# A change to a kernel

A Trainium2 kernel in Tile. Each change is traced through the code before it is run; then its result is given, and at the end why.

## The inputs

From the reference program:

~~~python
D_MODEL = 1024
BATCH = 1
SEQ = 256
DEPTH = 4
CTX_LEN = 256
GRID_W = 64
N_MIXERS = 3
N_DA = (DEPTH + 2) // 3
N_SW = (DEPTH + 1) // 3
N_SSD = DEPTH // 3
N_MOD = 6
NORM_EPS = 1e-6
ROPE_THETA = 10000.0
NEG_INF = -1e30
DA_HEADS = 8
DA_HEAD_DIM = 64
DA_WIDTH = 2 * DA_HEADS * DA_HEAD_DIM
DA_SCALE = DA_HEAD_DIM ** -0.5
DA_Q_BLOCK = 128
SW_HEADS = 16
SW_KV_HEADS = 4
SW_GROUP = SW_HEADS // SW_KV_HEADS
SW_HEAD_DIM = 64
SW_Q_WIDTH = SW_HEADS * SW_HEAD_DIM
SW_KV_WIDTH = SW_KV_HEADS * SW_HEAD_DIM
SW_WINDOW = 128
SW_BLOCK = 128
SW_SCALE = SW_HEAD_DIM ** -0.5
SSD_INNER = 2 * D_MODEL
SSD_HEAD_DIM = 64
SSD_HEADS = SSD_INNER // SSD_HEAD_DIM
SSD_GROUPS = 4
SSD_HPG = SSD_HEADS // SSD_GROUPS
SSD_STATE = 128
SSD_CONV = 5
SSD_CHUNK = 128
SSD_BC = SSD_GROUPS * SSD_STATE
SSD_CONV_CH = SSD_INNER + 2 * SSD_BC
SSD_IN = SSD_INNER + SSD_CONV_CH + 2 * SSD_HEADS
FFN_HIDDEN = -(-8 * D_MODEL // (3 * 256)) * 256
kernel_name = 'hybrid_interleaved_diffusion_trunk'
def setup_inputs(seed: int = 0) -> dict:
    key = jax.random.key(seed)
    ks = jax.random.split(key, 24)
    def nrm(k, shape, scale):
        return jax.random.normal(k, shape, jnp.float32) * scale
    D = D_MODEL
    dt0 = jnp.exp(jax.random.uniform(ks[20], (N_SSD, 2, SSD_HEADS), jnp.float32,
                                     minval=math.log(1e-3), maxval=math.log(1e-1)))
    return {
        'x': nrm(ks[0], (BATCH, SEQ, D), 1.0),
        'c': nrm(ks[1], (BATCH, D), 1.0),
        'ctx': nrm(ks[2], (BATCH, CTX_LEN, D), 1.0),
        'c_ctx': nrm(ks[3], (D,), 1.0),
        'ada_w': nrm(ks[4], (DEPTH, D, N_MOD * D), 0.5 * D ** -0.5),
        'ada_b': nrm(ks[5], (DEPTH, N_MOD * D), 0.02),
        'norm_g': 1.0 + nrm(ks[6], (DEPTH, 4, D), 0.05),
        'ffn_w_in': nrm(ks[7], (DEPTH, D, 2 * FFN_HIDDEN), D ** -0.5),
        'ffn_w_out': nrm(ks[8], (DEPTH, FFN_HIDDEN, D), FFN_HIDDEN ** -0.5),
        'da_w_qkv': nrm(ks[9], (N_DA, D, 3 * DA_WIDTH), D ** -0.5),
        'da_w_o': nrm(ks[10], (N_DA, DA_WIDTH, D), DA_WIDTH ** -0.5),
        'da_lambda': nrm(ks[11], (N_DA, 4, DA_HEAD_DIM), 0.1),
        'da_subln': 1.0 + nrm(ks[12], (N_DA, 2 * DA_HEAD_DIM), 0.05),
        'sw_w_qkv': nrm(ks[13], (N_SW, D, SW_Q_WIDTH + 2 * SW_KV_WIDTH), D ** -0.5),
        'sw_w_o': nrm(ks[14], (N_SW, SW_Q_WIDTH, D), SW_Q_WIDTH ** -0.5),
        'sw_sink': nrm(ks[15], (N_SW, SW_HEADS), 0.5),
        'ssd_w_in': nrm(ks[16], (N_SSD, D, SSD_IN), D ** -0.5),
        'ssd_conv_w': nrm(ks[17], (N_SSD, SSD_CONV, SSD_CONV_CH), SSD_CONV ** -0.5),
        'ssd_conv_b': nrm(ks[18], (N_SSD, SSD_CONV_CH), 0.02),
        'ssd_a_log': jnp.log(jax.random.uniform(ks[19], (N_SSD, 2, SSD_HEADS), jnp.float32, minval=1.0, maxval=16.0)),
        'ssd_dt_bias': dt0 + jnp.log(-jnp.expm1(-dt0)),
        'ssd_d_skip': 1.0 + nrm(ks[21], (N_SSD, SSD_HEADS), 0.1),
        'ssd_norm': 1.0 + nrm(ks[22], (N_SSD, SSD_INNER), 0.05),
        'ssd_w_out': nrm(ks[23], (N_SSD, SSD_INNER, D), SSD_INNER ** -0.5),
    }
def setup_inputs(seed=0):
    import zlib
    import numpy as np
    out = dict(_drawn_inputs(seed))
    spreads = {}
    factors = {'sw_sink': 8.0, 'ssd_conv_b': 7.923, 'ssd_d_skip': 8.0, 'ssd_norm': 4.151}
    for name, (base, spread) in spreads.items():
        noise = np.random.default_rng([zlib.crc32(name.encode()), seed]).standard_normal(out[name].shape)
        drawn = base * np.exp(spread * noise) if base else spread * noise
        out[name] = __import__('jax').numpy.asarray(drawn.astype(out[name].dtype))
    for name, factor in factors.items():
        out[name] = (out[name] * factor).astype(out[name].dtype)
    return out
~~~

## The kernel

This version passes the check below. Parts that the changes do not touch are left out, as marked.

~~~python
import itertools
import math
from contextlib import ExitStack, nullcontext
import numpy as np
import concourse.bass as bass
import concourse.tile as tile
from concourse import mybir
F32 = mybir.dt.float32
F32R = mybir.dt.float32r
I32 = mybir.dt.int32
AF = mybir.ActivationFunctionType
AL = mybir.AluOpType
AX = mybir.AxisListType
P = 128
D = 1024
KD = D // P
NT = 512
HALF = 256
# ... lines 19 to 24 left out
def f32(ap):
    return ap.bitcast(F32)
# ... lines 27 to 79 left out
def host_inputs(x, c, ctx, c_ctx, ada_w, ada_b, norm_g, ffn_w_in, ffn_w_out, da_w_qkv, da_w_o, da_lambda, da_subln, sw_w_qkv, sw_w_o, sw_sink,
# ... lines 81 to 98 left out
    a["fout0"] = np.stack([block_rows(ffn_w_out[i][: 2 * P], 2, 512)[0] for i in range(DEPTH)])
    a["fout1"] = np.stack([block_rows(ffn_w_out[i][2 * P :], 4, 256) for i in range(DEPTH)])
    for k, v in CONST_ARR.items():
        a["cst_" + k] = v
    nd = da_w_qkv.shape[0]
    a["daqk"] = np.stack(
# ... lines 105 to 109 left out
    a["dav"] = np.stack([pack_cols(da_w_qkv[j][:, 2 * D :], 256) for j in range(nd)])
    a["dao"] = np.stack([pack_cols(da_w_o[j], P) for j in range(nd)])
# ... lines 112 to 114 left out
    a["swqk"] = pack_cols(np.concatenate([sw[:, D : D + 256], q], axis=1), P)
    a["swv"] = pack_cols(sw[:, D + 256 :], 256)
    a["swo"] = pack_cols(so.reshape(4, 4, 64, D).transpose(1, 0, 2, 3).reshape(D, D), P)
    a["sink"] = np.ascontiguousarray(np.broadcast_to(sw_sink[0].reshape(1, 16), (P, 16)))
    w = ssd_w_in[0]
    z, xs, bm, cm, dt = np.split(w, [2 * D, 4 * D, 4 * D + 512, 4 * D + 1024], axis=1)
    cols = []
    for g in range(4):
        r, n = slice(512 * g, 512 * (g + 1)), slice(P * g, P * (g + 1))
        cols += [bm[:, n], cm[:, n], xs[:, r], z[:, r]]
    a["ssi"] = pack_cols(np.concatenate(cols, axis=1), P)
# ... lines 126 to 129 left out
    a["ssdtp"] = np.ascontiguousarray(np.stack([ssd_dt_bias[0].reshape(64), ssd_a_log[0].reshape(64)], axis=1))
    a["ssng"] = np.ascontiguousarray(
        np.stack([fm(ssd_norm[0]), fm(np.repeat(ssd_d_skip[0], 64))], axis=1)
# ... lines 133 to 138 left out
class Trunk:
# ... lines 140 to 148 left out
    ENG_GATE = ENG_SSQ = ENG_YO = 'vector'
    ENG_CD = 'gpsimd'
    ENG_MADD = 'vector'
    ACTTAP = 0
    SUMO = 7
    SUMH = (4, 2, 1)
    SUMOX = 6
    SUMHX = (4, 2)
# ... lines 157 to 171 stand in the diff
        self.tc, self.nc, self.ins, self.outs = tc, tc.nc, ins, outs
        self.layers = layers
        self.ctx = ctx
        pool = lambda n, **k: ctx.enter_context(tc.tile_pool(name=n, bufs=1, **k))
        self.main = pool("main")
        self.ps = pool("ps", space=bass.MemoryType.PSUM)
        self.dram = pool("dram", space=bass.MemoryType.DRAM)
        self.hs = None
        self.uid = 0
        self.poolw = set()
        self.wq, self.wloaded, self.wpos = [], {}, 0
        self.adaq = []
        self.adapend = []
    def t(self, shape, tag, bufs=1, dt=F32, pool=None):
        self.uid += 1
        return (pool or self.main).tile(list(shape), dt, tag=tag, name=f"{tag}_{self.uid}", bufs=bufs)
    def early(self):
        return self.tc.high_priority(self.EVP) if self.EVP else nullcontext()
    def psum(self, tag, w=512):
        self.uid += 1
        bufs = self.PSB[tag]
        return self.ps.tile([P, w], F32, tag=tag, name=f"{tag}_{self.uid}", bufs=bufs)
    def spec(self, key, ap, kc, w):
        if key[0] == "fin" and key[2] < self.POOLN or key[0] in ("daqk", "swqk") and len(self.wq) - self.mix0 < self.POOLM:
            self.poolw.add(len(self.wq))
        if key[0] == "ssi" and (len(self.wq) - self.mix0) % 10 in self.POOLS:
            self.poolw.add(len(self.wq))
        self.wq.append((key, ap, kc, w))
    def load_w(self, n):
        key, ap, kc, w = self.wq[n]
        nc = self.nc
        raw = self.t([P, kc, w], "wr", self.WR)
        h = self.t([P, kc, w], "wh", self.WB, F32R)
        l = self.t([P, kc, w], "wl", self.WB, F32R)
        nc.sync.dma_start(out=raw, in_=ap.rearrange("p (k n) -> p k n", k=kc))
        nc.scalar.activation(h, raw, AF.Copy)
        eng = nc.gpsimd if n in self.poolw or self.POOLCONV and n % self.POOLCONV == 0 else nc.vector
        eng.tensor_tensor(out=l, in0=raw, in1=f32(h), op=AL.subtract)
        self.wloaded[n] = W(h, l, kc, w)
    def next_w(self, key):
        n = self.wpos
        self.wpos += 1
        assert self.wq[n][0] == key, (self.wq[n][0], key)
        for m in range(n, min(len(self.wq), n + 1 + self.LOOK)):
            if m not in self.wloaded:
                self.load_w(m)
        if n % self.ADA_EVERY == 0:
            self.ada_step()
        return self.wloaded.pop(n) if m != n else self.wloaded[n]
    def lin(self, out, parts, c, ah, al, s):
        mm = self.nc.tensor.matmul
        a, b = s
        todo = [(wt, kw, ka) for wt, ks in parts for kw, ka in enumerate(ks)]
        for j, (wt, kw, ka) in enumerate(todo):
            wh = wt.h[:, kw, c * P : (c + 1) * P]
            wl = wt.l[:, kw, c * P : (c + 1) * P]
            mm(out, wh, ah[ka][:, a:b], start=j == 0, stop=False)
            mm(out, wh, al[ka][:, a:b], start=False, stop=False)
            mm(out, wl, ah[ka][:, a:b], start=False, stop=j == len(todo) - 1)
# ... lines 231 to 233 left out
    def ada_part(self, i, s, q):
        nc = self.nc
        if q == 0:
            self.adaps = self.psum("ad")
        for t in range(4 * q, 4 * q + 4):
            raw = self.t([P, 2, 512], "wr", self.WR)
            nc.sync.dma_start(out=raw, in_=self.ins["adaw"][i, s, t].rearrange("p (b n) -> p b n", b=2))
            k = t // 2
            for b in range(2):
                g = 64 * (t % 2) + 32 * b
                nc.tensor.matmul(
                    self.adaps[g : g + 32, :], self.act[:, k, :], raw[:, b, :], start=k == 0, stop=k == KD - 1,
                    skip_group_check=True, tile_position=(0, g),
                )
        if q == 3:
            ev = self.t([P, 512], "adaev", 1)
            nc.scalar.activation(ev, self.adaps, AF.Copy)
            self.adapend.append((i, s, ev))
    def ada_finish(self):
        nc = self.nc
        tt = nc.vector.tensor_tensor
# ... lines 255 to 259 left out
        for j in (2 * s, 2 * s + 1):
            m = self.m[i][j]
            bias = self.adab[:, i, 8 * j : 8 * j + 8].rearrange("p (q f) -> p q f", q=2)
# ... lines 263 to 267 left out
            if n is not None:
                if j in (1, 4):
                    nc.vector.tensor_scalar(out=m, in0=m, scalar1=1.0, scalar2=None, op0=AL.add)
                tt(out=m, in0=m, in1=self.ng[:, i, n, :].unsqueeze(2).to_broadcast([P, KD, 2]), op=AL.mult)
    def ada_step(self):
        if self.adapend:
            self.ada_finish()
        if self.adaq:
            self.ada_part(*self.adaq.pop(0))
    def ada_flush(self, i, j):
        upto = (i, j // 2)
        while self.adaq and self.adaq[0][:2] <= upto:
            self.ada_part(*self.adaq.pop(0))
        while self.adapend and self.adapend[0][:2] <= upto:
            self.ada_finish()
    def rsqrt(self, y, x, n):
        nc = self.nc
        tt, ts = nc.vector.tensor_tensor, nc.vector.tensor_scalar
        xh = self.t([P, n], f"rs_xh{n}", 2)
        a = self.t([P, n], f"rs_a{n}", 2)
        ts(out=y.bitcast(I32), in0=x.bitcast(I32), scalar1=-0.5, scalar2=1597463007.0, op0=AL.mult, op1=AL.add)
        ts(out=xh, in0=x, scalar1=-0.5, scalar2=None, op0=AL.mult)
        for _ in range(3):
            tt(out=a, in0=y, in1=y, op=AL.mult)
            tt(out=a, in0=a, in1=xh, op=AL.mult)
            nc.vector.scalar_tensor_tensor(out=y, in0=a, scalar=1.5, in1=y, op0=AL.add, op1=AL.mult)
    def stat(self, groups, div=D):
        nc = self.nc
        n = len(groups)
        ps = self.psum("sm")
        for j, chunks in enumerate(groups):
            for t in range(2):
                c = 2 * j + t
                for k, q in enumerate(chunks):
# ... lines 302 to 307 left out
        nc.vector.tensor_scalar(out=x, in0=ps[:, : 2 * n], scalar1=1.0 / div, scalar2=EPS, op0=AL.mult, op1=AL.add)
        self.rsqrt(y, x, 2 * n)
        r = self.psum("sm")
# ... lines 311 to 313 left out
    def gated(self, f, src, gate, s):
        nc = self.nc
        a, b = STREAMS[s]
        si = 0 if s == "c" else 1
        if f % 4 == 0:
            self.sq = self.t([P, 4, HALF], "sq", 2)
            self.sqs = [] if f == 0 else self.sqs
        q = self.sq[:, f % 4, :]
        nc.scalar.activation(q, src, AF.Square)
        nc.scalar.activation(self.o[f][:, a:b], src, AF.Identity, scale=gate[:, f, si : si + 1])
        if 0 < f <= (self.SUMO if self.hidden else self.SUMOX):
            getattr(nc, self.ENG_OACC).tensor_tensor(out=self.sqs[0], in0=self.sqs[0], in1=q, op=AL.add)
        else:
            self.sqs.append(q)
    def wide(self, t, k0, n, s):
        a, b = STREAMS[s]
        return t[:, k0 : k0 + n, a:b]
# ... lines 331 to 373 stand in the diff
        self.oall = self.t([P, KD, NT], "o")
        cut = lambda t: [t[:, k, :] for k in range(KD)]
        self.u = cut(self.uhall), cut(self.ulall)
        self.o = cut(self.oall)
    def ffn_specs(self, i):
        def fin(p):
            for j in range(sum(IN_PARTS[:p]), sum(IN_PARTS[: p + 1])):
                for x in range(2):
                    self.spec(("fin", i, j, x), self.ins["fin"][i, j, x], KD, P)
        def fout(p):
            for t in range(2 if p == 0 else 4):
                if p == 0:
                    self.spec(("fout", i, p, t), self.ins["fout0"][i, t], 2, 512)
                else:
                    self.spec(("fout", i, p, t), self.ins["fout1"][i, p - 1, t], 4, 256)
# ... lines 389 to 396 left out
    def ffn(self, i, u, streams, pool, gate, after):
# ... lines 398 to 401 left out
        def unit(j, wg, wu, s):
            a, b = s
            w = b - a
            pg, pu = self.psum("mm"), self.psum("sc")
            self.lin(pg[:, :w], [(wg, range(KD))], 0, u[0], u[1], s)
            self.lin(pu[:, :w], [(wu, range(KD))], 0, u[0], u[1], s)
            sg = self.t([P, NT], "sg", 2, pool=pool)
            hd = self.t([P, NT], "hd", 2, pool=pool)
            with self.early():
                nc.scalar.activation(sg[:, :w], pg[:, :w], AF.Silu)
                nc.vector.tensor_tensor(out=hd[:, :w], in0=pu[:, :w], in1=sg[:, :w], op=AL.mult)
            hh, hl = hid[j]
            nc.scalar.activation(hh[:, a:b], hd[:, :w], AF.Copy)
            nc.vector.tensor_tensor(out=hl[:, a:b], in0=hd[:, :w], in1=f32(hh[:, a:b]), op=AL.subtract)
        def fin(js, order):
            ws = []
            for j in js:
                hid[j] = tuple(self.t([P, NT], "hid", HID_TILES, F32R, pool=pool) for _ in range(2))
                ws.append((j, self.next_w(("fin", i, j, 0)), self.next_w(("fin", i, j, 1))))
# ... lines 421 to 427 left out
        def out(ps, blocks, c, s):
            ah = {k: hid[k][0] for _, kk in blocks for k in kk}
            al = {k: hid[k][1] for _, kk in blocks for k in kk}
            self.lin(ps, blocks, c, ah, al, s)
        def fout(p):
            a, b = full
            f = 0
            for t in range(2 if p == 0 else 4):
                wt = self.next_w(("fout", i, p, t))
                for c in range(wt.w // P):
                    ps = self.psum("mm")
                    out(ps[:, : b - a], [(wt, ks(p))], c, full)
                    if p == 0:
                        nc.scalar.activation(o[f][:, a:b], ps[:, : b - a], AF.Copy)
                    else:
                        nc.vector.tensor_tensor(out=o[f][:, a:b], in0=ps[:, : b - a], in1=o[f][:, a:b], op=AL.add)
# ... lines 444 to 452 left out
        self.ada_flush(i, 5)
        wa = [self.next_w(("fout", i, n - 2, t)) for t in range(4)]
        wb = [self.next_w(("fout", i, n - 1, t)) for t in range(4)]
        for s in streams:
            a, b = STREAMS[s]
            for t in range(4):
                for c in range(2):
                    f = 2 * t + c
                    ps = self.psum("mm")
                    out(ps[:, :HALF], [(wa[t], ks(n - 2)), (wb[t], ks(n - 1))], c, (a, b))
# ... lines 463 to 469 stand in the diff
        nc.scalar.activation(t, src, AF.Copy, scale=scale)
        rot = self.psum("sm")
        nc.tensor.matmul(rot[:, :HALF], self.cst["rot"], t, start=True, stop=True)
# ... lines 473 to 496 stand in the diff
        mm = nc.tensor.matmul
        for tt in range(a // P, b // P):
            ps = self.psum("mm")
            tk = slice(tt * P, (tt + 1) * P)
            for k in range(KD):
                wt, kw = wv[k // 4], k % 4
                mm(ps[:, :HALF], u[0][k][:, tk], wt.h[:, kw, :], start=k == 0, stop=False)
                mm(ps[:, :HALF], u[1][k][:, tk], wt.h[:, kw, :], start=False, stop=False)
                mm(ps[:, :HALF], u[0][k][:, tk], wt.l[:, kw, :], start=False, stop=k == KD - 1)
# ... lines 506 to 512 stand in the diff
        mm(out, lh, rl, start=False, stop=False)
        mm(out, ll, rh, start=False, stop=last)
    def h_spill(self):
        nc = self.nc
        if self.hs is None:
            self.hs = self.dram.tile([P, KD, NT], F32, name="hspill")
        for x, y in (STREAMS["c"], STREAMS["l"]):
            nc.sync.dma_start(out=self.hs[:, :, x:y], in_=self.hall[:, :, x:y])
        return self.t([P, KD * NT], "h")
    def h_reload(self):
        self.h_new()
        for x, y in (STREAMS["c"], STREAMS["l"]):
            self.nc.sync.dma_start(out=self.hall[:, :, x:y], in_=self.hs[:, :, x:y])
    def carve(self, scr, *sizes):
# ... lines 527 to 530 left out
        assert off <= KD * NT
        return out
    def att_split(self, a, uo, ks, streams):
        nc = self.nc
        for s in streams:
            x, y = STREAMS[s]
            for k in ks:
                nc.scalar.activation(uo[0][k][:, x:y], a[k][:, x:y], AF.Copy)
                nc.vector.tensor_tensor(
                    out=uo[1][k][:, x:y], in0=a[k][:, x:y], in1=f32(uo[0][k][:, x:y]), op=AL.subtract
                )
    def att_out(self, key, uo, streams, gate, after):
        ws = [self.next_w((key, f)) for f in range(KD)]
        for s in streams:
            x, y = STREAMS[s]
            for f in range(KD):
                ps = self.psum("mm")
# ... lines 548 to 550 left out
    def da_specs(self, i):
        j = i // 3
        for g in range(4):
            for c in range(4):
                self.spec(("daqk", i, g, (c + 2) % 4), self.ins["daqk"][j, 4 * g + (c + 2) % 4], KD, P)
            for c in range(2):
                self.spec(("dav", i, g, c), self.ins["dav"][j, g, :, 1024 * c : 1024 * (c + 1)], 4, 256)
        for f in range(KD):
            self.spec((("dao", i), f), self.ins["dao"][j, f], KD, P)
    def da_lambda(self, i):
# ... lines 561 to 564 left out
        nc.sync.dma_start(out=lp, in_=self.ins["lam"][:, j])
# ... lines 566 to 571 left out
        nc.vector.tensor_tensor(out=neg, in0=sm[:, 1:2], in1=sm[:, 0:1], op=AL.subtract)
        nc.vector.tensor_scalar(out=neg, in0=neg, scalar1=-lam_init, scalar2=None, op0=AL.add)
        g = self.t([P, 1], "sublng", 1)
        sl = self.t([P, 1], "sublnr", 1)
        nc.sync.dma_start(out=sl, in_=self.ins["subln"][:, j : j + 1])
        nc.vector.tensor_scalar(out=g, in0=sl, scalar1=1.0 - lam_init, scalar2=None, op0=AL.mult)
        return neg, g
    def da_head(self, hq, q, k, v, s, neg, pt4, pool):
        nc = self.nc
        a, b = STREAMS[s]
        nk = NT if s == "l" else HALF
        wth = self.t([P, 4, HALF], "wth", 1, F32R, pool=pool)
        wtl = self.t([P, 4, HALF], "wtl", 1, F32R, pool=pool)
        for qt in range(2):
            tk = slice(a + qt * P, a + (qt + 1) * P)
# ... lines 587 to 596 stand in the diff
                pt.append(p)
            nc.vector.reciprocal(out=sm, in_=sm)
            nc.vector.tensor_tensor(out=sm[:, 1:2], in0=sm[:, 1:2], in1=neg, op=AL.mult)
            p0, p1 = pt[0][:, :nk], pt[1][:, :nk]
            nc.vector.tensor_scalar(out=p0, in0=p0, scalar1=sm[:, 0:1], scalar2=None, op0=AL.mult)
            nc.vector.scalar_tensor_tensor(out=p0, in0=p1, scalar=sm[:, 1:2], in1=p0, op0=AL.mult, op1=AL.add)
            tp = self.psum("sm")
            for kt in range(nk // P):
                nc.tensor.transpose(tp[:, kt * P : (kt + 1) * P], p0[:, kt * P : (kt + 1) * P], self.cst["ident"])
            src = tp[:, :nk].rearrange("p (k q) -> p k q", q=P)
            dh = wth[:, : nk // P, qt * P : (qt + 1) * P]
            dl = wtl[:, : nk // P, qt * P : (qt + 1) * P]
            nc.scalar.activation(dh, src, AF.Copy)
            nc.vector.tensor_tensor(out=dl, in0=src, in1=f32(dh), op=AL.subtract)
        ps = self.psum("sm")
        hc = slice(hq * P, (hq + 1) * P)
        n = nk // P
        for kt in range(n):
            self.mm3(
                ps[:, :HALF], v[0][:, kt, hc], v[1][:, kt, hc], wth[:, kt, :], wtl[:, kt, :],
                first=kt == 0, last=kt == n - 1,
            )
        return ps
    def da_mixer(self, i, u, streams, pool, gate, after):
        nc = self.nc
        neg, gs = self.da_lambda(i)
        scr = self.h_spill()
        pts = self.carve(scr, NT, NT, NT, NT)
        pt4 = itertools.cycle(pts)
# ... lines 626 to 633 stand in the diff
                wq = [self.next_w(("daqk", i, g, c)) for c in range(2)]
# ... lines 635 to 650 stand in the diff
                uo = self.u
                self.att_split(on, uo, range(6), streams)
            for s in streams:
                x, y = STREAMS[s]
                os_, sq = [], []
                sqg = self.t([P, 4, HALF], "sq", 2)
                for hq in range(2):
                    ps = self.da_head(hq, q[hq], k[hq], v, s, neg, pt4, pool)
                    oc = on[2 * g + hq][:, x:y]
                    nc.scalar.activation(oc, ps[:, :HALF], AF.Copy)
                    sqt = sqg[:, hq, :]
                    nc.scalar.activation(sqt, oc, AF.Square)
                    os_.append(oc)
                    sq.append(sqt)
                for oc, rb in zip(os_, self.stat([[q] for q in sq], 128)):
# ... lines 666 to 669 left out
        self.ada_flush(i, 2)
        self.att_out(("dao", i), uo, streams, gate, after)
    def sw_specs(self, i):
        for c in range(4):
            self.spec(("swqk", i, c), self.ins["swqk"][c], KD, P)
        for c in range(2):
            self.spec(("swv", i, c), self.ins["swv"][0, :, 1024 * c : 1024 * (c + 1)], 4, 256)
        for c in range(4, 10):
# ... lines 678 to 684 stand in the diff
        wt = self.t([P, 4, HALF], "swt", 2, pool=pool)
        mx = self.t([P, 2], "mx", 3)
        sm = self.t([P, 2], "sm", 3)
        es = self.t([P, 2], "es", 3)
        pt = []
# ... lines 690 to 696 stand in the diff
            nc.vector.tensor_reduce(out=mx[:, qt : qt + 1], in_=ps[:, :nk], axis=AX.X, op=AL.max, negate=True)
            nc.vector.tensor_tensor(
                out=mx[:, qt : qt + 1], in0=mx[:, qt : qt + 1], in1=nsink[:, head : head + 1], op=AL.min
            )
            p = next(pt4)
            nc.scalar.activation(p[:, :nk], ps[:, :nk], AF.Exp, bias=mx[:, qt : qt + 1], accum_out=sm[:, qt : qt + 1])
            pt.append(p)
        nc.scalar.activation(es, mx, AF.Exp, bias=sink[:, head : head + 1])
        nc.vector.tensor_tensor(out=sm, in0=sm, in1=es, op=AL.add)
        nc.vector.reciprocal(out=sm, in_=sm)
        for qt in range(2):
            p = pt[qt]
            nc.vector.tensor_scalar(out=p[:, :nk], in0=p[:, :nk], scalar1=sm[:, qt : qt + 1], scalar2=None, op0=AL.mult)
            tp = self.psum("sm")
            for kt in range(nk // P):
                nc.tensor.transpose(tp[:, kt * P : (kt + 1) * P], p[:, kt * P : (kt + 1) * P], self.cst["ident"])
            nc.scalar.activation(
                wt[:, : nk // P, qt * P : (qt + 1) * P], tp[:, :nk].rearrange("p (k q) -> p k q", q=P), AF.Copy
            )
        return wt
    def sw_mixer(self, i, u, streams, pool, gate, after):
        nc = self.nc
        sink = self.t([P, 16], "sink")
        nsink = self.t([P, 16], "nsink")
        nc.sync.dma_start(out=sink, in_=self.ins["sink"])
        nc.vector.tensor_scalar(out=nsink, in0=sink, scalar1=-1.0, scalar2=None, op0=AL.mult)
        scr = self.h_spill()
# ... lines 724 to 745 stand in the diff
            for s in streams:
                a, b = STREAMS[s]
                n = 4 if s == "l" else 2
                for c in range(2):
                    ps = self.psum("sm")
# ... lines 751 to 757 stand in the diff
                                start=kt == 0, stop=kt == n - 1, tile_position=(0, 64 * hr), skip_group_check=True,
                            )
                    nc.scalar.activation(o[2 * g + c][:, a:b], ps[:, :HALF], AF.Copy)
                if g == 3:
                    self.att_split(o, uo, (6, 7), s)
        self.h_reload()
        self.ada_flush(i, 2)
        self.att_out(("swo", i), uo, streams, gate, after)
    def ssd_specs(self, i):
        self.spec(("ssdt", i), self.ins["ssdt"], KD, 64)
        for g in range(4):
            for n in (6, 7, 8, 9, 0, 1, 2, 3, 4, 5) if g == 0 else range(10):
                self.spec(("ssi", i, g, n), self.ins["ssi"][10 * g + n], KD, P)
        for g in range(4):
            for t in range(4):
                self.spec(("sso", i, g, t), self.ins["sso"][g, t], 4, 256)
    def conv_silu(self, ps, ci, dst, s, pool):
# ... lines 775 to 779 left out
        nc.scalar.activation(
            xp[:, s0:s1, 2 : 2 + HALF], ps[:, : ns * HALF].rearrange("p (s t) -> p s t", s=ns), AF.Copy
# ... lines 782 to 785 left out
        nc.scalar.activation(
            acc, xp[:, s0:s1, 0:HALF], AF.Identity, scale=tap(0), bias=self.cbt[:, ci : ci + 1]
        )
        if self.ACTTAP:
            tm = self.t([P, 2, HALF], "cw", 5, pool=pool)[:, :ns]
            nc.scalar.activation(tm, xp[:, s0:s1, 4 : 4 + HALF], AF.Copy, scale=tap(4))
            nc.gpsimd.tensor_tensor(out=acc, in0=acc, in1=tm, op=AL.add)
        for j in range(1, 5 - self.ACTTAP):
            nc.vector.scalar_tensor_tensor(
                out=acc, in0=xp[:, s0:s1, j : j + HALF], scalar=tap(j), in1=acc, op0=AL.mult, op1=AL.add
# ... lines 796 to 798 left out
        nc.vector.scalar_tensor_tensor(
            out=dst[:, a:b].rearrange("p (s t) -> p s t", s=ns), in0=th, scalar=1.0, in1=acc, op0=AL.add, op1=AL.mult
        )
    def ssd_params(self, pool):
# ... lines 803 to 807 left out
        for t, n in ((self.cwt, "sscw"), (self.cbt, "sscb"), (self.dtp, "ssdtp"), (self.sng, "ssng")):
            nc.gpsimd.dma_start(out=t, in_=self.ins[n])
# ... lines 810 to 820 left out
    def ssd_dt(self, ps, pool):
        nc = self.nc
        tt, ts, stt = nc.vector.tensor_tensor, nc.vector.tensor_scalar, nc.vector.scalar_tensor_tensor
# ... lines 824 to 827 left out
        nc.scalar.activation(e, e, AF.Exp, scale=-1.0)
# ... lines 829 to 831 left out
        tt(out=e, in0=e, in1=q, op=AL.mult)
        tt(out=q, in0=e, in1=e, op=AL.mult)
# ... lines 834 to 841 left out
        for src, dst in ((v, self.dtt), (e, at)):
# ... lines 843 to 858 left out
        tt(out=self.wst, in0=totv, in1=self.acs, op=AL.subtract)
        nc.scalar.activation(self.wst, self.wst, AF.Exp)
        tt(out=self.wst, in0=self.wst, in1=self.dtt, op=AL.mult)
# ... lines 862 to 871 left out
        tt(out=self.rows[64:], in0=rows[64:], in1=f32(self.rows[64:]), op=AL.subtract)
    def ssd_core(self, g, hf, bc, xf, sc, pool):
        nc = self.nc
        tt, ts, stt = nc.vector.tensor_tensor, nc.vector.tensor_scalar, nc.vector.scalar_tensor_tensor
        bfm, cfm = bc
        ident = self.cst["ident"]
        h0 = 8 * g + 4 * hf
# ... lines 879 to 975 left out
    def ssd_mixer(self, i, u, streams, pool, mgate, after):
# ... lines 977 to 979 left out
        sc = dict(zip(("btok", "cbu", "cbl", "xtok", "st"), self.carve(scr, NT, NT, NT, 2 * NT, 3 * NT)))
# ... lines 981 to 1006 left out
        for g in range(4):
# ... lines 1008 to 1010 left out
            dst = bc + xg
            ci = [16 + g, 20 + g] + [4 * g + n for n in range(4)]
            sq = self.t([P, 4, HALF], "sq", 2)
# ... lines 1014 to 1050 left out
            for n in range(4, 6):
                chunk(nw(n), dst[n], ci[n], "b")
# ... lines 1053 to 1057 left out
            self.ssd_core(g, 1, bc, xg[2:], sc, pool)
# ... lines 1059 to 1065 left out
        def load_y(g, j):
            for n in range(4):
                y = self.t([P, NT], "cw", 5, pool=pool)
                nc.sync.dma_start(out=y, in_=ys[4 * g + n])
                nc.scalar.activation(yh[4 * j + n], y, AF.Copy)
                nc.vector.tensor_tensor(out=yl[4 * j + n], in0=y, in1=f32(yh[4 * j + n]), op=AL.subtract)
        for g in range(2):
            load_y(g, g)
            for t in range(4):
                wt = self.next_w(("sso", i, g, t))
                for c in range(2):
                    f = 2 * t + c
                    ps = self.psum("mm")
                    self.lin(ps, [(wt, range(4 * g, 4 * g + 4))], c, yh, yl, STREAMS["b"])
                    if g == 0:
                        nc.scalar.activation(o[f], ps, AF.Copy)
                    else:
                        nc.vector.tensor_tensor(out=o[f], in0=ps, in1=o[f], op=AL.add)
        for g in (2, 3):
            load_y(g, g - 2)
        self.ada_flush(i, 2)
        wa = [self.next_w(("sso", i, 2, t)) for t in range(4)]
        wb = [self.next_w(("sso", i, 3, t)) for t in range(4)]
        for s in streams:
            a, b = STREAMS[s]
            for t in range(4):
                for c in range(2):
                    f = 2 * t + c
                    ps = self.psum("mm")
                    self.lin(ps[:, :HALF], [(wa[t], range(0, 4)), (wb[t], range(4, 8))], c, yh, yl, (a, b))
                    nc.vector.tensor_tensor(out=o[f][:, a:b], in0=ps[:, :HALF], in1=o[f][:, a:b], op=AL.add)
                    self.gated(f, o[f][:, a:b], mgate, s)
            after(s)
    def setup(self):
        nc, ins = self.nc, self.ins
        cv = self.t([P, KD, 2], "cv")
        self.adab = self.t([P, DEPTH, 48], "adab")
        self.ng = self.t([P, DEPTH, 4, KD], "ng")
        nc.sync.dma_start(out=cv, in_=ins["cv"])
        self.cst = {}
        self.consts("base", self.main)
        self.act = self.t([P, KD, 32], "act")
        nc.vector.memset(self.act, 0.0)
        nc.scalar.activation(self.act[:, :, 0:2], cv, AF.Silu)
        self.m = {}
# ... lines 1111 to 1122 stand in the diff
            off += w
    def h_new(self):
        self.hall = self.t([P, KD, NT], "h")
        self.h = [self.hall[:, k, :] for k in range(KD)]
    def run(self):
        self.setup()
        for i, mix, ff in self.layers:
            self.mix0 = len(self.wq)
            if mix:
                getattr(self, ("da_specs", "sw_specs", "ssd_specs")[i % 3])(i)
            if ff:
# ... lines 1134 to 1146 stand in the diff
            self.hidden = len(streams) == 2
            nxt = self.layers[n + 1][0] if n + 1 < len(self.layers) else None
            if mix:
                with self.tc.tile_pool(name=f"mix{i}", bufs=1) as pool:
                    def after(s):
                        self.residual(s)
                        self.ada_flush(i, 4)
                        self.prenorm(m[3], m[4], s)
                    self.consts("ssd" if i % 3 == 2 else "att", pool)
                    getattr(self, ("da_mixer", "sw_mixer", "ssd_mixer")[i % 3])(i, u, streams, pool, m[2], after)
            if nxt is not None:
                self.ada_begin(nxt)
            if ff:
                with self.tc.tile_pool(name=f"ffn{i}", bufs=1) as pool:
                    def after2(s):
                        self.residual(s)
                        if nxt is not None:
                            self.ada_flush(nxt, 1)
                            self.prenorm(self.m[nxt][0], self.m[nxt][1], s)
# ... lines 1166 to 1171 left out
    def store(self, s):
        x, y = STREAMS[s]
        if self.outs["out"].shape[2] == HALF:
# ... lines 1175 to 1177 left out
        for k in range(KD):
            self.nc.sync.dma_start(out=self.outs["out"][:, k, x - z : y - z], in_=self.h[k][:, x:y])
def build(tc, ins, outs, layers=tuple((i, True, True) for i in range(DEPTH))):
    with ExitStack() as ctx:
        Trunk(ctx, tc, ins, outs, layers).run()
def kernel(**inputs):
# ... lines 1184 to 1187 left out
    ins = {
        k[3:]: nc.dram_tensor(k, v.shape, mybir.dt.from_np(v.dtype), kind="ExternalInput").ap()
        for k, v in arrays.items()
    }
    outs = {"out": nc.dram_tensor("out_0_dram", (P, KD, HALF), F32, kind="ExternalOutput").ap()}
    with tile.TileContext(nc) as tc:
        build(tc, ins, outs)
# ... lines 1195 to 1197 left out
~~~

## The check

Each version is built for the chip and then run in the instruction-level simulator with its race detector on. The run must end, and the outputs must be finite and agree with the reference within bounds. A version can fail by a data race, a semaphore race, a deadlock, NaN or inf, wrong values, a read of memory that it has not written, or a refusal by the build. The simulator fills memory that was never written with NaN and refuses most reads of bytes that still belong to an earlier tile. Tile gives a tile its slot at its first write; tiles of one tag take their slots in the order in which the code first writes them, while other ready work may be reordered; a deadlock over slots is found when the kernel is built.

## Change 1, to the kernel above

~~~diff
--- before.py
+++ after.py
@@ -157,15 +157,23 @@
     RW = 4
     SW = 4
     UW = 1
-    UMODE = 8
+    UWS = 2
+    HLATE = 3
+    UMODES = (0, 1, 2, 3)
+    FIRST = {'c': (0, 1, 2), 'l': (3, 4, 5)}
     HPOOL = ()
+    HPOOLX = (0, 4)
+    RWX = 2
+    SWX = 2
     POOLN = 0
     POOLM = 0
     POOLS = ()
     EVP = 0
     POOLCONV = 1
-    QK = 8
-    SWQK = 8
+    QL = 2
+    SWQ = 4
+    PAIR = 1
+    ENG_STACK = 'sync'
     VT = 2
     PSB = {"mm": 3, "sc": 2, "sm": 2, "ad": 1}
     def __init__(self, ctx, tc, ins, outs, layers):
@@ -331,43 +339,43 @@
     def residual(self, s):
         nc = self.nc
         (r,) = self.stat([self.sqs])
-        n = self.RW
+        n, pool = (self.RW, self.HPOOL) if self.hidden else (self.RWX, self.HPOOLX)
         for j in range(0, KD, n):
             o, h = self.wide(self.oall, j, n, s), self.wide(self.hall, j, n, s)
             nc.vector.tensor_tensor(out=o, in0=o, in1=r.unsqueeze(1).to_broadcast([P, n, HALF]), op=AL.mult)
-            getattr(nc, "gpsimd" if j in self.HPOOL else "vector").tensor_tensor(out=h, in0=h, in1=o, op=AL.add)
-    def prenorm(self, shift, scale, s):
-        nc = self.nc
-        si = 0 if s == "c" else 1
+            getattr(nc, "gpsimd" if j in pool else "vector").tensor_tensor(out=h, in0=h, in1=o, op=AL.add)
+    def normed(self, s, n):
+        nc = self.nc
         sq = [self.t([P, 4, HALF], "sq", 2) for _ in range(2)]
-        n = self.SW
-        for j in range(0, KD, n):
-            nc.scalar.activation(sq[j // 4][:, j % 4 : j % 4 + n, :], self.wide(self.hall, j, n, s), AF.Square)
+        w, sums = (self.SW, self.SUMH) if self.hidden else (self.SWX, self.SUMHX)
+        for j in range(0, KD, w):
+            nc.scalar.activation(sq[j // 4][:, j % 4 : j % 4 + w, :], self.wide(self.hall, j, w, s), AF.Square)
         cut = [q[:, k, :] for q in sq for k in range(4)]
-        for n in self.SUMH if self.hidden else self.SUMHX:
-            x = sq[1] if n == 4 else sq[0][:, n:]
-            nc.vector.tensor_tensor(out=sq[0][:, :n], in0=sq[0][:, :n], in1=x[:, :n], op=AL.add)
-            cut = cut[:n]
+        for c in sums:
+            x = sq[1] if c == 4 else sq[0][:, c:]
+            nc.vector.tensor_tensor(out=sq[0][:, :c], in0=sq[0][:, :c], in1=x[:, :c], op=AL.add)
+            cut = cut[:c]
         (r,) = self.stat([cut])
-        n = self.UW
         for j in range(0, KD, n):
             o, h = self.wide(self.oall, j, n, s), self.wide(self.hall, j, n, s)
-            uh, ul = self.wide(self.uhall, j, n, s), self.wide(self.ulall, j, n, s)
             nc.vector.tensor_tensor(out=o, in0=h, in1=r.unsqueeze(1).to_broadcast([P, n, HALF]), op=AL.mult)
-            if j < self.UMODE:
-                for k in range(n):
-                    nc.scalar.activation(
-                        o[:, k], o[:, k], AF.Identity, scale=scale[:, j + k, si : si + 1], bias=shift[:, j + k, si : si + 1]
-                    )
-                nc.scalar.activation(uh, o, AF.Copy)
+            yield j
+    def modulate(self, shift, scale, s, j, n, act=range(KD)):
+        nc = self.nc
+        si = 0 if s == "c" else 1
+        o = self.wide(self.oall, j, n, s)
+        uh, ul = self.wide(self.uhall, j, n, s), self.wide(self.ulall, j, n, s)
+        for k in range(n):
+            g, h = scale[:, j + k, si : si + 1], shift[:, j + k, si : si + 1]
+            if j + k in act:
+                nc.scalar.activation(o[:, k], o[:, k], AF.Identity, scale=g, bias=h)
             else:
-                for k in range(n):
-                    nc.vector.tensor_scalar(
-                        out=o[:, k], in0=o[:, k], scalar1=scale[:, j + k, si : si + 1],
-                        scalar2=shift[:, j + k, si : si + 1], op0=AL.mult, op1=AL.add,
-                    )
-                nc.scalar.activation(uh, o, AF.Copy)
-            nc.vector.tensor_tensor(out=ul, in0=o, in1=f32(uh), op=AL.subtract)
+                nc.vector.tensor_scalar(out=o[:, k], in0=o[:, k], scalar1=g, scalar2=h, op0=AL.mult, op1=AL.add)
+        nc.scalar.activation(uh, o, AF.Copy)
+        nc.vector.tensor_tensor(out=ul, in0=o, in1=f32(uh), op=AL.subtract)
+    def prenorm(self, shift, scale, s):
+        for j in self.normed(s, self.UW):
+            self.modulate(shift, scale, s, j, self.UW)
     def work_tiles(self):
         self.uhall = self.t([P, KD, NT], "uh", dt=F32R)
         self.ulall = self.t([P, KD, NT], "ul", dt=F32R)
@@ -463,7 +471,19 @@
                     nc.vector.tensor_tensor(out=o[f][:, a:b], in0=ps[:, :HALF], in1=o[f][:, a:b], op=AL.add)
                     self.gated(f, o[f][:, a:b], gate, s)
             after(s)
-    def rope(self, src, hh, hl, scale):
+    def stack(self, src, dst, kind, scale, cols):
+        nc = self.nc
+        a, b, lo = (t[:, cols] for t in dst)
+        nc.scalar.activation(a, src, AF.Copy, scale=scale)
+        nc.scalar.activation(b[64:], src[64:], AF.Copy, scale=scale)
+        if scale == 1.0:
+            nc.vector.tensor_tensor(out=lo, in0=src, in1=f32(a), op=AL.subtract)
+        else:
+            nc.vector.scalar_tensor_tensor(out=lo, in0=src, scalar=scale, in1=f32(a), op0=AL.mult, op1=AL.subtract)
+        dma = getattr(nc, self.ENG_STACK).dma_start
+        dma(out=a[64:], in_=lo[:64] if kind == "q" else a[:64])
+        dma(out=b[:64], in_=lo[64:] if kind == "q" else b[64:])
+    def rope(self, src, scale):
         nc = self.nc
         t = self.t([P, HALF], "v", 4)
         u = self.t([P, HALF], "v", 4)
@@ -473,24 +493,32 @@
         getattr(nc, self.ENG_ROPE).tensor_tensor(out=t, in0=t, in1=self.cst["cos"], op=AL.mult)
         nc.vector.tensor_tensor(out=u, in0=rot[:, :HALF], in1=self.cst["sin"], op=AL.mult)
         nc.vector.tensor_tensor(out=u, in0=u, in1=t, op=AL.add)
-        nc.scalar.activation(hh, u, AF.Copy)
-        nc.vector.tensor_tensor(out=hl, in0=u, in1=f32(hh), op=AL.subtract)
-    def ctx_split(self, src, hh, hl, scale):
-        nc = self.nc
-        nc.scalar.activation(hh, src, AF.Copy, scale=scale)
-        if scale == 1.0:
-            nc.vector.tensor_tensor(out=hl, in0=src, in1=f32(hh), op=AL.subtract)
-        else:
-            nc.vector.scalar_tensor_tensor(out=hl, in0=src, scalar=scale, in1=f32(hh), op0=AL.mult, op1=AL.subtract)
-    def qk_chunk(self, wt, u, dst, scale, s):
+        return u
+    def qk_chunk(self, wt, u, dst, kind, s):
         a, b = STREAMS[s]
+        scale = 0.125 if kind == "q" else 1.0
         ps = self.psum("mm")
         self.lin(ps[:, : b - a], [(wt, range(KD))], 0, u[0], u[1], (a, b))
-        with self.early():
-            if s != "l":
-                self.ctx_split(ps[:, :HALF], dst[0][:, :HALF], dst[1][:, :HALF], scale)
-            if s != "c":
-                self.rope(ps[:, b - a - HALF : b - a], dst[0][:, HALF:NT], dst[1][:, HALF:NT], scale)
+        if s != "l":
+            self.stack(ps[:, :HALF], dst, kind, scale, slice(0, HALF))
+        if s != "c":
+            self.stack(self.rope(ps[:, b - a - HALF : b - a], scale), dst, kind, 1.0, slice(HALF, NT))
+    def qk_tiles(self, tag, n, pool):
+        lo = (tag, n) if tag[-1] == "k" else ("ql", self.QL)
+        return [
+            self.t([P, NT], t, m, F32R, pool=pool) for t, m in ((tag, n), (tag, n), lo)
+        ]
+    def scores(self, outs, q, k, heads, tk, nk):
+        mm = self.nc.tensor.matmul
+        for o, m in zip(outs, heads):
+            mm(o, q[m][:, tk], k[m][:, :nk], start=True, stop=False)
+        for o, m in zip(outs, heads):
+            r = slice(64 * m, 64 * m + 64)
+            mm(o, q[m][r, tk], k[2][r, :nk], start=False, stop=True)
+    def ctx_split(self, src, hh, hl):
+        nc = self.nc
+        nc.scalar.activation(hh, src, AF.Copy)
+        nc.vector.tensor_tensor(out=hl, in0=src, in1=f32(hh), op=AL.subtract)
     def v_tokens(self, wv, u, dst, s):
         nc = self.nc
         a, b = STREAMS[s]
@@ -506,7 +534,7 @@
             if dst[1] is None:
                 nc.scalar.activation(dst[0][:, tt, :], ps[:, :HALF], AF.Copy)
             else:
-                self.ctx_split(ps[:, :HALF], dst[0][:, tt, :], dst[1][:, tt, :], 1.0)
+                self.ctx_split(ps[:, :HALF], dst[0][:, tt, :], dst[1][:, tt, :])
     def mm3(self, out, lh, ll, rh, rl, first=True, last=True):
         mm = self.nc.tensor.matmul
         mm(out, lh, rh, start=first, stop=False)
@@ -587,10 +615,12 @@
             mx = self.t([P, 2], "mx", 3)
             sm = self.t([P, 2], "sm", 3)
             pt = []
-            for m in range(2):
-                r = slice(64 * m, 64 * m + 64)
-                ps = self.psum("sc")
-                self.mm3(ps[:, :nk], q[0][r, tk], q[1][r, tk], k[0][r, :nk], k[1][r, :nk])
+            pss = [self.psum("sc") for _ in range(2)]
+            if self.PAIR:
+                self.scores([ps[:, :nk] for ps in pss], q, k, range(2), tk, nk)
+            for m, ps in enumerate(pss):
+                if not self.PAIR:
+                    self.scores([ps[:, :nk]], q, k, [m], tk, nk)
                 nc.vector.tensor_reduce(out=mx[:, m : m + 1], in_=ps[:, :nk], axis=AX.X, op=AL.max, negate=True)
                 p = next(pt4)
                 nc.scalar.activation(p[:, :nk], ps[:, :nk], AF.Exp, bias=mx[:, m : m + 1], accum_out=sm[:, m : m + 1])
@@ -626,8 +656,8 @@
         on = self.o
         want_ctx = "c" in streams
         for g in range(4):
-            k = [[self.t([P, NT], "qk", self.QK, F32R, pool=pool) for _ in range(2)] for _ in range(2)]
-            q = [[self.t([P, NT], "qk", self.QK, F32R, pool=pool) for _ in range(2)] for _ in range(2)]
+            k = [self.qk_tiles("dk", 6, pool) for _ in range(2)]
+            q = [self.qk_tiles("dq", 4, pool) for _ in range(2)]
             v = [self.t([P, 4, 256], "vt", self.VT, F32R, pool=pool) for _ in range(2)]
             if g == 0:
                 wk = [self.next_w(("daqk", i, g, 2 + c)) for c in range(2)]
@@ -635,16 +665,16 @@
                 wv = [self.next_w(("dav", i, g, c)) for c in range(2)]
                 for s in "cl":
                     for c in range(2):
-                        self.qk_chunk(wk[c], u, k[c], 1.0, s)
+                        self.qk_chunk(wk[c], u, k[c], "k", s)
                     if s in streams:
                         for c in range(2):
-                            self.qk_chunk(wq[c], u, q[c], 0.125, s)
+                            self.qk_chunk(wq[c], u, q[c], "q", s)
                     self.v_tokens(wv, u, v, s)
             else:
                 for c in range(2):
-                    self.qk_chunk(self.next_w(("daqk", i, g, 2 + c)), u, k[c], 1.0, "b")
+                    self.qk_chunk(self.next_w(("daqk", i, g, 2 + c)), u, k[c], "k", "b")
                 for c in range(2):
-                    self.qk_chunk(self.next_w(("daqk", i, g, c)), u, q[c], 0.125, "b" if want_ctx else "l")
+                    self.qk_chunk(self.next_w(("daqk", i, g, c)), u, q[c], "q", "b" if want_ctx else "l")
                 wv = [self.next_w(("dav", i, g, c)) for c in range(2)]
                 self.v_tokens(wv, u, v, "b")
             if g == 3:
@@ -678,7 +708,7 @@
             self.spec(("swqk", i, c), self.ins["swqk"][c], KD, P)
         for f in range(KD):
             self.spec((("swo", i), f), self.ins["swo"][f], KD, P)
-    def sw_head(self, head, r, q, k, s, sink, nsink, pt4, pool):
+    def sw_head(self, head, hr, q, k, s, sink, nsink, pt4, pool):
         nc = self.nc
         a, b = STREAMS[s]
         nk = NT if s == "l" else HALF
@@ -690,7 +720,7 @@
         for qt in range(2):
             tk = slice(a + qt * P, a + (qt + 1) * P)
             ps = self.psum("sc")
-            self.mm3(ps[:, :nk], q[0][r, tk], q[1][r, tk], k[0][r, :nk], k[1][r, :nk])
+            self.scores([ps[:, :nk]], q, k, [hr], tk, nk)
             if s == "l":
                 kb = slice(HALF + (1 - qt) * P, HALF + (2 - qt) * P)
                 nc.vector.tensor_tensor(out=ps[:, kb], in0=ps[:, kb], in1=self.cst[f"band{qt}"], op=AL.add)
@@ -724,22 +754,22 @@
         pt4 = itertools.cycle(self.carve(scr, NT, NT, NT, NT))
         o = self.o
         v = self.t([P, 4, 256], "swv", 1, pool=pool)
-        k = [[self.t([P, NT], "swk", 4, F32R, pool=pool) for _ in range(2)] for _ in range(2)]
+        k = [self.qk_tiles("swk", 6, pool) for _ in range(2)]
         for g in range(4):
-            q = [[self.t([P, NT], "qk", self.SWQK, F32R, pool=pool) for _ in range(2)] for _ in range(2)]
+            q = [self.qk_tiles("swq", self.SWQ, pool) for _ in range(2)]
             if g == 0:
                 wk = [self.next_w(("swqk", i, c)) for c in range(2)]
                 wq = [self.next_w(("swqk", i, 2 + c)) for c in range(2)]
                 wv = [self.next_w(("swv", i, c)) for c in range(2)]
                 for s in streams:
                     for c in range(2):
-                        self.qk_chunk(wk[c], u, k[c], 1.0, s)
+                        self.qk_chunk(wk[c], u, k[c], "k", s)
                     for c in range(2):
-                        self.qk_chunk(wq[c], u, q[c], 0.125, s)
+                        self.qk_chunk(wq[c], u, q[c], "q", s)
                     self.v_tokens(wv, u, (v, None), s)
             else:
                 for c in range(2):
-                    self.qk_chunk(self.next_w(("swqk", i, 2 + 2 * g + c)), u, q[c], 0.125, "b")
+                    self.qk_chunk(self.next_w(("swqk", i, 2 + 2 * g + c)), u, q[c], "q", "b")
             if g == 3:
                 uo = self.u
                 self.att_split(o, uo, range(6), streams)
@@ -751,7 +781,7 @@
                     for hr in range(2):
                         kv = 2 * c + hr
                         r = slice(64 * hr, 64 * hr + 64)
-                        wt = self.sw_head(4 * kv + g, r, q[c], k[c], s, sink, nsink, pt4, pool)
+                        wt = self.sw_head(4 * kv + g, hr, q[c], k[c], s, sink, nsink, pt4, pool)
                         for kt in range(n):
                             nc.tensor.matmul(
                                 ps[r, :HALF], v[:, kt, 64 * kv : 64 * kv + 64], wt[:, kt, :],
@@ -1111,12 +1141,11 @@
         self.h_new()
         h = self.hall
         nc.scalar.dma_start(out=h[:, :, 0:HALF], in_=ins["h0"][:, :, 0:HALF])
-        nc.scalar.dma_start(out=h[:, :, HALF:NT], in_=ins["h0"][:, :, HALF:NT])
         nc.scalar.dma_start(out=self.adab, in_=ins["adab"])
         nc.scalar.dma_start(out=self.ng, in_=ins["ng"])
     def consts(self, name, pool):
         t = self.t([P, CONST_ARR[name].shape[1]], "cst_" + name, pool=pool)
-        self.nc.gpsimd.dma_start(out=t, in_=self.ins["cst_" + name])
+        (self.nc.gpsimd if name == "base" else self.nc.sync).dma_start(out=t, in_=self.ins["cst_" + name])
         off = 0
         for k, w in CONST_COLS[name]:
             self.cst[k] = t[:, off : off + w]
@@ -1134,13 +1163,24 @@
                 self.ffn_specs(i)
         first = self.layers[0][0]
         self.ada_begin(first)
-        self.ada_flush(first, 1)
         self.work_tiles()
         u = self.u
         m = self.m[first]
-        self.hidden = False
+        self.hidden = True
+        for _ in self.normed("c", 4):
+            pass
+        for n in range(self.HLATE):
+            self.ada_part(*self.adaq.pop(0))
+        self.nc.sync.dma_start(out=self.hall[:, :, HALF:NT], in_=self.ins["h0"][:, :, HALF:NT])
+        self.ada_flush(first, 1)
         for s in ("c", "l"):
-            self.prenorm(m[0], m[1], s)
+            if s == "l":
+                for _ in self.normed(s, 4):
+                    pass
+            for n in self.FIRST[s]:
+                self.load_w(n)
+            for j in range(0, KD, self.UWS):
+                self.modulate(m[0], m[1], s, j, self.UWS, self.UMODES)
         for n, (i, mix, ff) in enumerate(self.layers):
             m = self.m[i]
             streams = ["l"] if i == DEPTH - 1 else ["c", "l"]
~~~

### Trace

1. The diff, hunk by hunk.
 - Class constants: `UWS = 2`, `HLATE = 3`, `UMODES`, `FIRST`, `HPOOLX`, `RWX`, `SWX`, `QL = 2`, `SWQ = 4`, `PAIR = 1` and `ENG_STACK = 'sync'`. `UMODE`, `QK` and `SWQK` go.
 - `residual`: width and Pool choice depend on `self.hidden`; it touches `oall` and `hall`.
 - `prenorm`: split into the generator `normed` and into `modulate`; touches `sq`, `oall`, `uhall`, `ulall`.
 - New `stack`: writes three F32R tiles and issues two DMAs. `rope` now returns `u`.
 - `qk_chunk`, `qk_tiles`, `scores`, `ctx_split`, `v_tokens`: tags `dk`, `dq`, `swk`, `swq`, `ql`.
 - `da_head`, `da_mixer`, `sw_head`, `sw_mixer`: use the stacked layout; in `da_head` both `sc` banks are taken before the reads.
 - `setup`, `consts`: the second half of `h0` moves to `run`; non-base constants load on sync.
 - `run`: early `normed("c", 4)`, three ada parts, the latent load, early `load_w` of 0 to 5.

2. `residual`. For the layer with one stream, n = 2 gives j = 0, 2, 4, 6, and j = 0 and 4 go to GpSimd. Operands `h` and `o` are SBUF tiles, so GpSimd may read them. Each slice `j : j + 2` stays below 8, and `for j in range(0, KD, n)` covers all chunks once.

3. `normed`. With w = 4: j = 0 fills `sq[0]`, and j = 4 fills `sq[1]`. With w = 2: j = 6 writes `sq[1][:, 2:4]`. The sums (4, 2, 1) leave one slice; (4, 2) leave two, and `cut = cut[:c]` hands exactly those to `stat`. Does the generator body run when the result is unused? `for _ in self.normed("c", 4): pass` exhausts it, so o is written for j = 0 and 4.

4. `modulate`. For j = 0, 2 with n = 2 the chunks 0 to 3 are in `UMODES` and take ScalarE; chunks 4 to 7 take VectorE with two [P, 1] fp32 scalars. Both give o·scale + shift. The `prenorm` call leaves `act=range(KD)`, so all chunks take ScalarE as before. Writes of `uh` are followed by `ul = o - uh`, the same split.

5. Start-up. `setup` loads columns 0:256 of `h`, and `normed("c", 4)` reads only those. Who writes 256:512 before `normed("l", 4)`? `self.nc.sync.dma_start(out=self.hall[:, :, HALF:NT]` stands earlier in code order, and Tile puts the dependency in. The three pops take ada parts from the head of `adaq`, and `ada_flush(first, 1)` takes what remains of that part. The body of `ada_begin` is left out, so the entries themselves cannot be listed. For j = 0 the modulate then reads `m[0]`, `m[1]` after the flush in code order.

6. Early weights. For layer 0 the queue begins with daqk c = 2, 3, 0, 1, then dav 0, 1, that is n = 0 to 5. `FIRST` loads 0, 1, 2 then 3, 4, 5, and `if m not in self.wloaded` stops a second load. The first writes of `wr`, `wh`, `wl` stay in queue order. The mixer already holds six at once at g = 0 (`wk`, `wq`, `wv`). `WB` and `WR` are left out, but six live weights are needed in the passing code as well.

7. The layout of `stack`, as arithmetic. For q: a = [qh0; qh1], then `dma(out=a[64:], in_=lo[:64])` gives a = [qh0; ql0]. b[64:] = qh1 and b[:64] = lo[64:] gives b = [ql1; qh1]. For k: a = [kh0; kh0], b = [kh1; kh1], lo = [kl0; kl1]. `scores` for m = 0 gives qh0·kh0 + ql0·kh0, then rows 0:64 of q[0] against k[2] give qh0·kl0. For m = 1: ql1·kh1 + qh1·kh1, then qh1·kl1. These are the three products of the old `mm3`. `lo` reads all of `a` before the DMA overwrites a[64:], a write after read that Tile tracks. The values are right provided the DMAs run.

8. Tags. `qk_tiles("dk", 6)` twice takes six `dk` slots per g. `dq` takes four and `ql` two. First-write order is a, b, lo of chunk 0 and then of chunk 1, the same on each g. Reuse at g = 1 waits only for readers of g = 0, all earlier in code order, so no cycle over slots appears. In the sliding mixer `swk` has 6, `swq` 4 and `ql` 2, which is 12 tiles against 12 before. The attention pool grows by 12 − 8 = 4 tiles of 2 KiB; the total cannot be formed with the lines left out.

9. Is each operand of the new DMAs legal for its queue? `qk_tiles` creates every tile as `self.t([P, NT], t, m, F32R, pool=pool)`. `stack` takes `a, b, lo = (t[:, cols] for t in dst)`, with no bitcast. So `dma(out=a[64:], in_=lo[:64] if kind == "q" else a[:64])` has a float32r destination and a float32r source. The queue is `getattr(nc, self.ENG_STACK).dma_start` with `ENG_STACK = 'sync'`, which is HWDGE. The Trainium skill, in "DMA: Bandwidth & Descriptors", says that a DMA reads a float32r source as float32, so a float32r destination always counts as a cast, and that a cast is reserved for DMAs from GpSimd and enforced at build time. Equal dtypes on both sides therefore do not save the line. `f32()` exists and is used on ALU inputs, but neither side here goes through it.

10. Does another printed DMA write a float32r tile from sync, which would contradict step 9? `load_w` loads `raw`, an F32 tile, and makes `h` by ScalarE. `load_y` loads `y`, F32, and makes `yh` by ScalarE. `h_spill` and `h_reload` use F32 tiles. The constants and `adaw` go to F32 tiles. None does, so the two DMAs in `stack` are the first of their kind in the printed lines.

11. When is the line met? At layer 0, g = 0, s = "c", c = 0, `qk_chunk` calls `self.stack(ps[:, :HALF], dst, kind, scale, slice(0, HALF))` for k. It is traced during the build, on every schedule.

12. `scores` on the array. Matmul 1 for bank A has K = 128; the closing matmul uses rows 0:64 for bank A and rows 64:128 for bank B. The two half-row matmuls write different banks, since `pss` holds two `sc` tiles. Within one bank, a full-height matmul and a half-height one follow each other and share array rows, so they are not disjoint row tiles. With PAIR = 1 the reads of `ps` follow both groups, and each tile has its own start and stop.

13. The other edges close. `b[64:]` and `src[64:]` start at partition 64 on both sides. `scalar_tensor_tensor` in `stack` has one PSUM tensor input and one in SBUF. `v_tokens` calls the new four-argument `ctx_split` properly. `sw_head` receives `hr` and passes `[hr]`, while `r` stays in use for the PSUM slice.

14. Weighing. Start-up order, split, tags and score algebra all hold. The finding that is met first, on every schedule, is the sync-queue DMA into a float32r tile at its first call in layer 0, which should be refused by the build. The remaining doubt is whether the builder really treats float32r to float32r as a cast when both sides carry the same name; the rule cited says that it does.

Verdict before the run: the build refuses it (chance of passing: 27 in 100).

### Result

The version was refused by the build.

~~~text
ValueError: only gpsimd can initiate dmas that cast (dtypes that differ, or float32r to float32r), but attempted to cast in_=AP(tensor=Tile(name='dk_77_315', shape=VecI64([128, 512]), dtype=dt.float32r, base_partition=0, manual_sbuf_range=None, manual_base_name=None, donated_from=None), offset=0, ap=[[512, 64], [1, 256]], const_val=None, runtime_checks=(), dep_tracking_offset=None) to out=AP(tensor=Tile(name='dk_77_315', shape=VecI64([128, 512]), dtype=dt.float32r, base_partition=0, manual_sbuf_range=None, manual_base_name=None, donated_from=None), offset=32768, ap=[[512, 64], [1, 256]], const_val=None, runtime_checks=(), dep_tracking_offset=None)
  line 1196, in run: getattr(self, ("da_mixer", "sw_mixer", "ssd_mixer")[i % 3])(i, u, streams, pool, m[2], after)
  line 668, in da_mixer: self.qk_chunk(wk[c], u, k[c], "k", s)
  line 503, in qk_chunk: self.stack(ps[:, :HALF], dst, kind, scale, slice(0, HALF))
  line 484, in stack: dma(out=a[64:], in_=lo[:64] if kind == "q" else a[:64])
~~~

## Trying a fix

Step 9 found this fault: the message names dk_77_315, float32r on both sides, from a[:64] at offset 0 to a[64:] at offset 32768 = 64 · 512, on sync. A repair needs a queue allowed to cast; ENG_STACK moves both stack copies there and keeps their float32r type.

~~~diff
--- before.py
+++ after.py
@@ -174,5 +174,5 @@
     SWQ = 4
     PAIR = 1
-    ENG_STACK = 'sync'
+    ENG_STACK = 'gpsimd'
     VT = 2
     PSB = {"mm": 3, "sc": 2, "sm": 2, "ad": 1}
~~~

The message itself allows gpsimd to start float32r to float32r copies, and both calls in stack take their queue from ENG_STACK. The values are already rounded, so the copy should keep them. The copies now share Pool's queue with the weight subtractions, but their dependencies follow code order. What remains is a hidden fault, chiefly the four extra 2 KiB tiles per partition in the attention pool, whose total rests on left-out lines. Chance of passing: 77 in 100.

The patched version passed the check.

The run confirms that float32r copies from gpsimd are accepted and that the attention pool's extra tiles fit; the patched version was not run on a chip. The patch cures the fault for the check and mends both calls in `stack`, since both take their queue from `ENG_STACK`. It gives up the change's sync queue: the copies are now issued from the queue that also carries the weight subtractions. The message does not print the queue; `ENG_STACK = 'sync'` gives it. Nor does a repair need a queue allowed to cast, as the try said: the message counts dtypes that differ and float32r to float32r as casts, so a copy with both sides viewed as float32 through `f32()` falls outside it on sync as well.

## Why change 1 failed

Only a DMA issued from gpsimd may cast, and a copy from float32r to float32r counts as a cast. The message states this rule, and the Trainium skill's page on DMA agrees with it. Before the change no printed DMA wrote a float32r tile: the halves of `q` and `k` were written by ScalarE and VectorE alone.

On a chip. The build refuses this version, so no program exists and nothing reaches a chip.

The trace in hindsight. Step 9 decided it, and step 11 named the right first call, which the traceback confirms as far as the `qk_chunk` call with kind "k".

The result settles the doubt of step 14: equal float32r names still count as a cast. The patched version, with only `ENG_STACK` altered, also shows that the stacked scores, start-up order, slots and space together meet the check; no run tested any of these hunks alone. Steps 5 and 6 rested partly on left-out lines, the body of `ada_begin` and the values of `WB` and `WR`.

To carry over. When a change adds a DMA from a queue other than gpsimd, check the dtypes of both its sides, because dtypes that differ, and float32r to float32r, count as a cast, which is refused on any queue but gpsimd. Viewing both sides as float32, where the bytes are only to be copied, or issuing the DMA from gpsimd avoids that refusal.
